# A change to a kernel

A Trainium2 kernel in raw Bass. Each change is traced through the code before it is run; then its result is given, and at the end why.

## The inputs

From the reference program:

~~~python
D_MODEL = 1024
BATCH = 1
SEQ = 512
DEPTH = 1
CHUNK = 64
N_PREV_CHUNKS = 8
HEAD_DIM = 64
N_HEADS_A = 8
REL_CLIP = 128
N_HEADS_B = 8
N_KV_B = 2
N_IDX_HEADS = 8
IDX_DIM = 64
TOPK_MAX = 256
Q_BLOCK = 128
ROPE_THETA = 500000.0
ROT_DIM = HEAD_DIM // 4
D_FF = 2816
EPS = 1e-6
WIDTH_A = N_HEADS_A * HEAD_DIM
WIDTH_B = N_HEADS_B * HEAD_DIM
WIDTH_KV_B = N_KV_B * HEAD_DIM
SPLIT_SIZES = (WIDTH_A, WIDTH_A, WIDTH_A,
               WIDTH_B, WIDTH_KV_B, WIDTH_KV_B,
               N_IDX_HEADS * IDX_DIM, IDX_DIM,
               N_IDX_HEADS,
               D_MODEL, D_MODEL)
D_IN = sum(SPLIT_SIZES)
N_MIXERS = 2
SB_HEADS = 16
SB_HEAD_DIM = D_MODEL // SB_HEADS
LRU_WIDTH = D_MODEL
LRU_BLOCKS = 16
LRU_BLOCK_W = LRU_WIDTH // LRU_BLOCKS
LRU_C = 8.0
CONV_W = 4
NORM_EPS = 1e-6
_drawn_inputs = setup_inputs
def setup_inputs(seed=0):
    out = dict(first_inputs(seed))
    for name, value in second_inputs(seed + 1).items():
        if name != "x":
            out[name + "_2"] = value
    return out
def setup_inputs(seed=0):
    import zlib
    import numpy as np
    out = dict(_drawn_inputs(seed))
    spreads = {}
    factors = {'n1_g': 4.362,
     'n2_g': 4.548,
     'rel_bias': 4.402,
     'n3_g': 6.512,
     'l0_ff1_norm_2': 6.249,
     'l0_mix_norm_2': 4.459,
     'l0_sb_q_norm_2': 8.0,
     'l0_sb_k_norm_2': 8.0,
     'l0_ff2_norm_2': 8.0}
    for name, (base, spread) in spreads.items():
        noise = np.random.default_rng([zlib.crc32(name.encode()), seed]).standard_normal(out[name].shape)
        drawn = base * np.exp(spread * noise) if base else spread * noise
        out[name] = __import__('jax').numpy.asarray(drawn.astype(out[name].dtype))
    for name, factor in factors.items():
        out[name] = (out[name] * factor).astype(out[name].dtype)
    return out
~~~

## The kernel

This version passes the check below. Parts that the changes do not touch are left out, as marked.

~~~python
from contextlib import ExitStack
import numpy as np
import concourse.bass as bass
from concourse import mybir
F32, F32R, BF16 = mybir.dt.float32, mybir.dt.float32r, mybir.dt.bfloat16
ACT, ALU = mybir.ActivationFunctionType, mybir.AluOpType
P = 128
TOK = 512
D = 1024
DT = D // P
FT = 2816 // P
QT = TOK // P
HD = 64
HEADS = 8
SB_HEADS = 16
# ... lines 16 to 21 left out
UK = 8
# ... lines 23 to 25 left out
PAIRS = SB_HEADS // 2
# ... lines 27 to 44 left out
KI, QI, KB, VB, QB, QA, KA, VA = range(8)
PROJ = [(KI, 0)] + [(QI, t) for t in range(4)] + [(what, t) for t in range(4) for what in (QA, KA, VA)] + [
    (KB, 0), (VB, 0), (QB, 0), (QB, 1), (QB, 2), (QB, 3)]
PROJ_ALONE = 8
ROPE = [n for n, (what, _) in enumerate(PROJ) if what in (KI, QI, KB, QB)]
VALUES = [n for n, (what, _) in enumerate(PROJ) if what in (VA, VB)]
QUERY = (QI, QB, QA)
STORED = {KI: 0, QI: 1, QA: 5, KA: 9, VA: 13, KB: 17, VB: 18, QB: 19}
AGAIN = (U_GATE + NSLOT - 1) // NSLOT * NSLOT
STREAM = [(0, 0), (1, 0)]
for _t in range(PAIRS - 1):
    STREAM += [(0, _t + 1), (1, _t + 1), (2, _t)]
STREAM += [(2, PAIRS - 1)]
LEAD = 3 * UK + 6
OUT_AT = [24, 25, 26, 27, 28, 30, 31, 32]
OUT_BANK = [6, 7, 6, 7, 3, 0, 5, 2]
OUT_FIRST = [6, 6, 6, 7]
AT_AGAIN = 29
# ... lines 63 to 71 stand in the diff
INDEX_AT = [place for place in ((3, 4), (4, 2), (5, 0), (5, 5), (6, 3), (7, 2)) for _ in range(2)]
ROUNDS = TOPK // 8
TOP_EACH = 2
STEPS = [(0, i, c) for c in range(4) for i in range(QT)] + [(1, i, c) for i in range(QT) for c in range(4)]
HALF = len(STEPS) // 2
HEADS_OF = [[(2 * c, 2 * c + 1) for c in range(4)], [(c, 4 + (c ^ 1)) for c in range(4)]]
GROUPS = 2 * QT
LAST_STEP = len(STEPS) + 1
BETWEEN = len(PROJ) - PROJ_ALONE + 2 * DT
def filled(t):
    first = (len(PROJ) - PROJ_ALONE) * UK
    if t < 0:
        return 0
    if t < 2 * HALF:
        return first * (t + 1) // (2 * HALF)
    return first + 2 * DT * UK * (t + 1 - 2 * HALF) // (2 * (LAST_STEP + 1 - HALF))
STARTS = [next(t for t in range(2 * LAST_STEP + 2) if filled(t) > UK * n) for n in range(BETWEEN)]
ENDS = [next(t for t in range(2 * LAST_STEP + 2) if filled(t) >= UK * (n + 1)) for n in range(BETWEEN)]
def turned_in(m):
    first = [PROJ_ALONE - 1] if m == 0 else []
    return first + [PROJ_ALONE + n for n in range(len(PROJ) - PROJ_ALONE)
# ... lines 93 to 100 left out
def build(nc, ctx, weights, consts, consts_b, ropes, rel, gain_cols, head_gains, x, out):
# ... lines 102 to 126 left out
    ident, mean_all = (const[:, n, :] for n in range(2))
    mean_head_r = place("const_r", [P, P], F32R)
    region = (fixed[0] + 511) // 512 * 512
    at = [region]
    h_hi = place("h_hi", [P, FT, TOK], F32R, at)
    h_lo = place("h_lo", [P, FT, TOK], F32R, at)
    scratch = place("scratch", [P, 7, TOK], F32, at)
    at = [region]
# ... lines 135 to 137 left out
    at = [region]
    qa = place("qa", [P, 2, TOK], F32, at)
    ka = place("ka", [P, 2, TOK], F32, at)
    va = place("va", [P, 2, QT, P], F32, at)
# ... lines 142 to 145 left out
    vb = place("vb", [P, QT, P], F32, at)
    mask = [place(f"mask{i}", [P, P * (i + 1)], F32, at) for i in range(QT)]
    at = [region + 25 * TOK * 4]
# ... lines 149 to 156 left out
    p_all = place("p_all", [P, 2, QT, TOK], F32, [over_ob[0]])
    qi = place("qi", [P, 4, TOK], F32, over_ob)
    ki = place("ki", [P, TOK], F32, over_ob)
    at = [region]
    gates = place("gates", [P, 2 * DT, TOK], F32, at)
    at = [region + 12 * TOK * 4]
# ... lines 163 to 166 left out
    wide = [P * (i + 1) for i in range(QT)]
    col = [wide[3] + wide[2], wide[3] + wide[2] + wide[0], wide[3], 0]
    long = [TOK - P * j for j in range(QT)]
    row = [0, long[0], long[0] + long[1] + long[3], long[0] + long[1]]
    turned = 3 * TOK
    SBW = sum(wide)
    at = [region]
    sb_q = [place(f"sb_q_{part}", [P, TOK], F32R, at) for part in ("hi", "lo")]
    sb_k = [place(f"sb_k_{part}", [P, TOK], F32R, at) for part in ("hi", "lo")]
    q_both = [place(f"q_both_{a}", [P, TOK], F32R, at) for a in range(2)]
    k_twice = [[place(f"k_{part}_twice_{a}", [P, TOK], F32R, at) for part in ("hi", "lo")] for a in range(2)]
    sb_v = place("sb_v", [P, QT, P], F32, at)
    so_hi = place("so_hi", [P, DT, TOK], F32R, at)
    so_lo = place("so_lo", [P, DT, TOK], F32R, at)
    sb_e = place("sb_e", [P, SBW], F32, at)
    sb_s = place("sb_s", [P, SBW], F32, at)
    sb_w = [place(f"sb_w_{a}", [P, SBW], F32, at) for a in range(2)]
    goes_on = place("goes_on", [P, SBW], F32, at)
    qk_sq = [[place(f"q_sq_{part}", [P, TOK], F32R, at) for part in ("hi", "lo")]]
    assert at[0] <= region + 2 * FT * TOK * 4
    at = [region + 2 * FT * TOK * 4 + 2 * TOK * 4]
    qk_sq += [[place(f"k_sq_{part}", [P, TOK], F32R, at) for part in ("hi", "lo")]]
    PS = ctx.enter_context(nc.psum_tensor("ps", [P, 8, TOK], F32))
    ps_flat = PS[:, :, :].rearrange("p b n -> p (b n)")
    names = """hi_done lo_done half_hi_done half_lo_done unit_done consts_in to_round_in gains_in head_gains_in rope_in bias_in cols_ready
# ... lines 192 to 199 left out
        qk_made qk_sq_done qk_sq_hi qk_sq_split qk_ms qk_ln qk_inv qk_normed qk_hi qk_split sv_made sv_turned sv_copied goes_on_made
        z_done abs_done e_done l_done sp_done sums_done lw_done
        w_done w_turned w_copied sb_pv so_hi_done so_lo_done x_part again_done stored""".split()
    S = {name: ctx.enter_context(nc.semaphore(name)) for name in names}
    raw_landed = [ctx.enter_context(nc.semaphore(f"raw_landed{s}")) for s in range(NSLOT)]
    stacked = [ctx.enter_context(nc.semaphore(f"stacked{a}")) for a in range(2)]
    x_landed = [ctx.enter_context(nc.semaphore(f"x_landed{k}")) for k in range(DT)]
    def evacuated_1(n):
        what, t = PROJ[n]
        if n in ROPE:
            return S["rope_cosed"], ROPE.index(n) + 1
        if n in VALUES:
            return S["v_made"], VALUES.index(n) + 1
# ... lines 213 to 219 left out
    def evacuated_2(n):
        c, t = STREAM[n]
        return (S["sv_made"], t + 1) if c == 2 else (S["qk_made"], 2 * t + c + 1)
    block = ctx.enter_context(nc.Block())
    @block.sync
    def _(sp):
# ... lines 226 to 234 left out
        load(2, 2)
        sp.dma_start(const[:, :, :], consts[:, 0:2]).then_inc(S["consts_in"], 16)
        sp.dma_start(to_round[:, :], consts[:, 3]).then_inc(S["to_round_in"], 16)
        load(3, 3)
        sp.dma_start(head_gain[:, 0:2], head_gains).then_inc(S["head_gains_in"], 16)
        with sp.Fori(1, U_PROJ // NSLOT) as it:
            for s in range(NSLOT):
                load_next(it, s)
        for n, (what, t) in enumerate(PROJ):
            sp.wait_ge(S["lo_done"], U_PROJ + n + 1 - NSLOT)
            s = (U_PROJ + n) % NSLOT
            sp.dma_start(raw[s][:, :, :], weights[U_PROJ + STORED[what] + t]).then_inc(raw_landed[s], 16)
        for u in range(U_GATE, AGAIN):
            sp.wait_ge(S["lo_done"], u + 1 - NSLOT)
            load(u, u % NSLOT)
        with sp.Fori(AGAIN // NSLOT, U_QKV // NSLOT) as it:
            for s in range(NSLOT):
# ... lines 252 to 257 stand in the diff
                    sp.wait_ge(S["z_done"], 2 * t - 1 + a)
# ... lines 259 to 265 stand in the diff
        for u in range(U_QKV // NSLOT * NSLOT, U_FFN4):
            n, s = u - U_QKV, u % NSLOT
            if n == 7 or n in range(10, 10 + 3 * PAIRS - 3, 3):
                stack((n - 7) // 3)
            sp.wait_ge(S["lo_done"], u + 1 - NSLOT)
            if n < 0:
                load(u, s)
            elif n < QKV_UNITS:
                c, t = STREAM[n]
                sp.dma_start(raw[s][:, :, :], weights[U_QKV + 3 * t + c]).then_inc(raw_landed[s], 16)
            elif n == AT_AGAIN:
                sp.dma_start(raw[s][:, :, :].rearrange("p (u k) c -> p u k c", u=4),
                             weights[U_SBO:U_SBO + 4, :, 6:8, :].rearrange("u p k c -> p u k c"))\
                    .then_inc(raw_landed[s], 16)
            else:
                sp.dma_start(raw[s][:, :, :], weights[U_SBO + OUT_AT.index(n)]).then_inc(raw_landed[s], 16)
        with sp.Fori(U_FFN4 // NSLOT, UNITS // NSLOT) as it:
# ... lines 283 to 285 left out
        for n in range(DT - 1):
            sp.wait_ge(S["x_updated"], DT * FFN_RES[3] + n + 1)
            sp.dma_start(out[:, n, :], X[:, n, :]).then_inc(S["stored"], 16)
        for e in range(2):
            sp.wait_ge(S["x_updated"], DT * FFN_RES[3] + DT + e)
            half = slice(TOK // 2 * e, TOK // 2 * (e + 1))
            sp.dma_start(out[:, DT - 1, half], X[:, DT - 1, half]).then_inc(S["stored"], 16)
        sp.wait_ge(S["stored"], 16 * (DT + 1))
    @block.gpsimd
    def _(pool):
        def rest(turn, s):
            pool.wait_ge(S["hi_done"], NSLOT * turn + (s + 1))
            nc.gpsimd.tensor_tensor(w_lo[s][:, :, :], raw[s][:, :, :], w_hi[s][:, :, :].bitcast(F32),
                                    ALU.subtract).then_inc(S["lo_done"], 1)
        pool.wait_ge(S["lo_done"], NSLOT)
        with pool.Fori(1, U_QKV // NSLOT) as it:
            for s in range(NSLOT):
# ... lines 303 to 312 stand in the diff
                rest(it, s)
        for s in range(UNITS % NSLOT):
            rest(UNITS // NSLOT, s)
    @block.tensor
    def _(pe):
        def unit(u, s, outs, tiles, before=None, start=True, stop=True, part=None, half=False):
            k0, k1 = part or (0, len(tiles))
            if k0 == 0 and half:
                pe.wait_ge(S["half_lo_done"], 1)
            elif k0 == 0:
                pe.wait_ge(S["lo_done"], u + 1)
            for k in range(k0, k1):
                if half and k == UK // 2:
                    pe.wait_ge(S["lo_done"], u + 1)
                hi, lo = tiles[k]
                if before:
                    before(k)
# ... lines 330 to 352 left out
        def bank_left(residuals, bank):
            at = LAST_BANK.index(bank) if residuals == FFN_RES[3] else DT - 4 + bank
            pe.wait_ge(S["x_updated"], DT * (residuals - 1) + at + 1)
        def ffn_up(n):
# ... lines 357 to 375 left out
            else:
                unit(0, 0, [0] * UK, xn, first_unit_waits(FFN_INPUT[n], FFN_STAT[n]))
                unit(1, 1, [1] * UK, xn, half=True)
# ... lines 379 to 383 left out
        def residual(u0, kinds, tiles, ready, freed, freed0):
            def body(it):
                for j in range(4):
                    pe.wait_ge(freed, 4 * it + (freed0 + j - 3))
                    for c, (k0, k1) in enumerate(kinds):
                        n_u = 4 * len(kinds)
                        at_unit = j * len(kinds) + c
                        unit(n_u * it + (u0 + at_unit), (u0 + at_unit) % NSLOT, [j] * (k1 - k0), tiles[k0:k1],
                             (lambda k, k0=k0: ready(k0 + k)) if j == 0 else None,
# ... lines 393 to 395 left out
        def ffn_down(n):
            def ready(k):
# ... lines 398 to 403 left out
            residual(FFN_BASE[n] + UP_UNITS, DOWN,
                     [(h_hi[:, k, :], h_lo[:, k, :]) for k in range(FT)], ready, freed, freed0)
        def index_scores(p):
# ... lines 407 to 414 left out
            for a in range(2):
                rows = slice(HD * a, HD * a + HD)
                pe.matmul(PS[:, index_bank(p) + a, 0:P * (i + 1)], qi[rows, t, P * i:P * (i + 1)],
                          ki[rows, 0:P * (i + 1)], start=True, stop=True).then_inc(S["idx_done"], 1)
        def projection_1():
            order = [(n, k) for n in range(PROJ_ALONE) for k in range(UK)]
            order[UK - 1:UK + 1] = [(1, 0), (0, UK - 1)]
            for n, k in order:
# ... lines 423 to 429 left out
                if (n, k) == (2, 2):
                    pe.wait_ge(S["wi_made"], 1)
                    for i in range(QT):
                        last = pe.transpose(PS[:, 6, 8 * i:8 * i + 8],
                                            scratch[HD:HD + HEADS, 6, P * i:P * (i + 1)],
                                            ident[HD:HD + HEADS, HD:HD + HEADS])
# ... lines 436 to 439 left out
        def turn_values_1(n):
            v = VALUES.index(n)
            pe.wait_ge(S["v_made"], v + 1)
            for i in range(QT):
                last = pe.transpose(PS[:, 7, P * i:P * (i + 1)], v_flat[:, P * i:P * (i + 1)], ident)
# ... lines 445 to 454 left out
        def scores(m):
# ... lines 456 to 463 left out
            for a in range(2):
                rows = slice(HD * a, HD * a + HD)
# ... lines 466 to 468 left out
        def turn_weights(n):
            br, i, c = STEPS[n]
            for a in range(2):
# ... lines 472 to 474 left out
                for j in range(i + 1):
                    last = pe.transpose(PS[:, 6 + a, P * j:P * (j + 1)],
                                        scratch[:, 2 * (n % 2) + a, P * j:P * (j + 1)], ident)
                last.then_inc(S["p_turned"], 1)
        def weigh_branch_a(c):
# ... lines 480 to 483 left out
            for j in range(QT):
                for a in range(2):
                    d = slice(HD * a, HD * a + HD)
# ... lines 487 to 489 left out
        def weigh_values(n):
            br, i, c = STEPS[n]
            group, e = divmod(n, 4)
            if br == 0:
                if e == QT - 1:
# ... lines 495 to 501 left out
            for j in range(i + 1):
                for a in range(2):
                    h = HEADS_OF[br][c][a]
                    cols, to = slice(HD * a, HD * a + HD), slice(HD * (h % 2), HD * (h % 2) + HD)
# ... lines 506 to 509 left out
        def attention_1():
            pe.wait_ge(S["relu_done"], 2 * len(INDEX))
            for m in range(LAST_STEP + 1):
# ... lines 513 to 516 left out
                if 1 <= m <= len(STEPS):
                    for n in turned_in(m - 1):
                        pe.wait_ge(S["v_copied"], VALUES.index(n) + 1)
# ... lines 520 to 542 left out
        def project(k0, k1):
            order = [*range(k0, k1)]
            if k0 == 0:
                order[UK - 1:UK + 1] = [UK, UK - 1]
            for g in order:
                n, k = divmod(g, UK)
                if k == 0 and n >= 2:
                    pe.wait_ge(*evacuated_2(n - 2))
                unit(U_QKV + n, (U_QKV + n) % NSLOT, [6 + n % 2] * UK, xn,
                     first_unit_waits(T_FFN3, S_FFN3) if n == 0 else None, part=(k, k + 1))
        def head_mean_square(t, c):
            pe.wait_ge(S["qk_sq_split"], 2 * t + c + 1)
            if t == 0 and c == 0:
                pe.wait_ge(S["x_updated"], DT * (FFN_RES[2] + 1))
            if t >= 2 and c == 0:
                pe.wait_ge(S["w_copied"], 2 * t - 2)
            pe.matmul(PS[:, 3 + c, :], mean_head_r[:, :], qk_sq[c][0][:, :], start=True, stop=False)
            pe.matmul(PS[:, 3 + c, :], mean_head_r[:, :], qk_sq[c][1][:, :], start=False, stop=True)\
              .then_inc(S["qk_ms"], 1)
        def turn_values(t):
            pe.wait_ge(S["sv_made"], t + 1)
            pe.wait_ge(S["w_copied"], 2 * t + 1)
            for i in range(QT):
                last = pe.transpose(PS[:, 4, P * i:P * (i + 1)], scratch[:, 6, P * i:P * (i + 1)], ident)
            last.then_inc(S["sv_turned"], 1)
        def stick_scores(h):
            t, a = divmod(h, 2)
            pe.wait_ge(stacked[a], 16 * 6 * (t + 1))
            if h:
                pe.wait_ge(S["lw_done"], h)
            for i in (3, 2, 0, 1):
                for part in k_twice[a]:
                    last = pe.matmul(ps_flat[:, col[i]:col[i] + wide[i]], q_both[a][:, P * i:P * (i + 1)],
                                     part[:, 0:wide[i]], start=(i > 0 and part is k_twice[a][0]),
                                     stop=(part is k_twice[a][1]), skip_group_check=True)
            last.then_inc(S["z_done"], 1)
        def turn_sticks(h, base):
            t, odd = divmod(h, 2)
            pe.wait_ge(S["w_done"], h + 1)
            if h == SB_HEADS - 1:
                pe.wait_ge(S["lw_done"], h + 1)
            elif odd:
                pe.wait_ge(S["sv_copied"], t + 1)
            elif t + 1 < PAIRS:
                pe.wait_ge(S["qk_ln"], 2 * t + 4)
            if not odd and t:
                pe.wait_ge(S["so_lo_done"], t)
            if h:
                pe.wait_ge(S["w_copied"], h)
            for i in range(QT):
                for j in range(i + 1):
                    to = base + row[j] + P * (i - j)
                    last = pe.transpose(ps_flat[:, to:to + P], sb_s[:, col[i] + P * j:col[i] + P * (j + 1)], ident)
            last.then_inc(S["w_turned"], 1)
        def weigh(t):
            pe.wait_ge(S["w_copied"], 2 * t + 2)
# ... lines 599 to 603 left out
            for j in range(QT):
                for a in range(2):
                    d = slice(HD * a, HD * a + HD)
                    last = pe.matmul(PS[d, 5, P * j:TOK], sb_v[:, j, d], sb_w[a][:, row[j]:row[j] + long[j]],
                                     start=(j == 0), stop=True, skip_group_check=True)
            last.then_inc(S["sb_pv"], 1)
        so = [(so_hi[:, k, :], so_lo[:, k, :]) for k in range(DT)]
        def out_part(n, k0, k1):
            whole = OUT_FIRST[n] if n < 4 else DT
            unit(U_QKV + OUT_AT[n], (U_QKV + OUT_AT[n]) % NSLOT, [OUT_BANK[n]] * whole, so[:whole],
                 lambda k: pe.wait_ge(S["so_lo_done"], k + 1), part=(k0, k1))
# ... lines 615 to 628 left out
                last.then_inc(S["again_done"], 1)
        def mixer_2():
            project(0, 2 * UK - 2)
            head_mean_square(0, 0)
            project(2 * UK - 2, 2 * UK + 5)
            head_mean_square(0, 1)
            project(2 * UK + 5, LEAD)
            for h in range(SB_HEADS):
                t, odd = divmod(h, 2)
                at = LEAD + 3 * UK * t
                stick_scores(h)
                if h:
                    turn_sticks(h - 1, turned)
                if h == 0:
                    project(at, at + 5)
                    head_mean_square(1, 0)
                    project(at + 5, at + 10)
# ... lines 646 to 668 stand in the diff
                    weigh(t - 1)
                    out_part(1, 4, 6)
# ... lines 671 to 691 stand in the diff
            pe.wait_ge(S["x_part"], 4)
            again(1, 0)
            pe.wait_ge(S["sv_copied"], PAIRS)
            again(2, 0)
            weigh(PAIRS - 1)
            out_part(5, 0, 3)
            out_part(4, 7, 8)
            again(0, 1)
            again(1, 1)
            again(2, 1)
            again(3, 0)
            out_part(5, 3, DT)
            out_part(6, 0, DT)
            out_part(7, 0, DT)
        pe.wait_ge(S["zeros_made"], 1)
        for _ in range(WARM):
            pe.matmul(PS[:, 7, :], zeros[:, 0:P], zeros[:, :], start=True, stop=True)
# ... lines 709 to 722 left out
    def _(act):
        def copy(dst, src):
            return nc.scalar.activation(dst, src, ACT.Copy)
        def round_weights(u, s, turn):
# ... lines 727 to 729 left out
            copy(w_hi[s][:, :, :], raw[s][:, :, :]).then_inc(S["hi_done"], 1)
# ... lines 731 to 764 left out
        def ffn_up(n):
            def tile(F, j, first=False):
                u = FFN_BASE[n] + 2 * F if isinstance(F, int) else None
                if first:
# ... lines 769 to 784 left out
                copy(h_hi[:, F, :], scratch[:, 2 + j, :]).then_inc(S["h_hi_done"], 1)
            tile(0, 0, first=True)
# ... lines 787 to 802 left out
        def projection_1():
# ... lines 804 to 807 left out
            for n in range(PROJ_ALONE):
# ... lines 809 to 811 left out
                if n == 1:
                    act.wait_ge(S["rope_added"], 1)
                    act.dma_start(ki[HD:P, :], ki[0:HD, :]).then_inc(S["ki_twice"], 16)
# ... lines 815 to 822 left out
        def copy_values(n):
            v = VALUES.index(n)
# ... lines 825 to 828 left out
            copy(dst, PS[:, 7, :].rearrange("p (i n) -> p i n", i=QT)).then_inc(S["v_copied"], 1)
        def round_group(g):
            act.wait_ge(S["pv_done"], g + 1 if g < QT else 4 * g - 8)
            if g < QT:
                dst, src = o_hi[0][:, g, :], PS[:, g % 2, :]
            else:
                dst = o_hi[1][:, :, P * (g - QT):P * (g - QT + 1)]
                src = PS[:, g % 2, :].rearrange("p (c n) -> p c n", c=4)
            copy(dst, src).then_inc(S["o_hi_done"], 1)
        def copy_turned(m):
# ... lines 839 to 841 left out
            W = P * (i + 1)
            if br == 0 and c:
                act.wait_ge(S["pv_done"], c)
            elif br == 1 and m - 1 > HALF:
                act.wait_ge(S["pv_done"], m - 1 - HALF + QT)
            for a in range(2):
# ... lines 848 to 852 left out
                copy(dst, src).then_inc(S["pt_copied"], 1)
        def attention_1():
            for m in range(LAST_STEP + 1):
                for t in (2 * m, 2 * m + 1):
                    if t in STARTS:
                        ahead(unit_between(STARTS.index(t)))
# ... lines 859 to 862 left out
                if m < len(STEPS):
                    W = P * (STEPS[m][1] + 1)
# ... lines 865 to 874 left out
        def merge():
# ... lines 876 to 880 left out
            for n in range(DT):
                ahead(U_GATE + 2 * DT + n)
                if n + 1 < DT:
                    sigmoids(n + 1)
                act.wait_ge(S["merged"], n + 1)
                copy(m_hi[:, n, :], scratch[:, 5 + n % 2, :]).then_inc(S["m_hi_done"], 1)
        def mixer_2():
            def head_square(t, c):
                act.wait_ge(S["qk_made"], 2 * t + c + 1)
                nc.scalar.activation(scratch[:, 4 + c, :], scratch[:, c, :], ACT.Square)\
                  .then_inc(S["qk_sq_done"], 1)
                if t:
                    act.wait_ge(S["qk_ms"], 2 * t + c - 1)
                act.wait_ge(S["qk_sq_done"], 2 * t + c + 1)
                copy(qk_sq[c][0][:, :], scratch[:, 4 + c, :]).then_inc(S["qk_sq_hi"], 1)
            def head_rms(t, c):
                act.wait_ge(S["qk_ms"], 2 * t + c + 1)
                nc.scalar.activation(scratch[:, 4 + c, :], PS[:, 3 + c, :], ACT.Ln, bias=eps_col[:, 0:1])\
                  .then_inc(S["qk_ln"], 1)
# ... lines 900 to 905 stand in the diff
                    act.wait_ge(S["sb_pv"], t)
                copy(sb_v[:, :, :], PS[:, 4, :].rearrange("p (i n) -> p i n", i=QT)).then_inc(S["sv_copied"], 1)
            def round_out(t):
                act.wait_ge(S["sb_pv"], t + 1)
                copy(so_hi[:, t, :], PS[:, 5, :]).then_inc(S["so_hi_done"], 1)
            def round_unit(n):
                u = U_QKV + n
                round_weights(u, u % NSLOT, u // NSLOT)
            act.preload_act_table_set("natural_log_exp_and_others")
            ahead(U_QKV)
            root_mean_square(S_FFN3)
            head_square(0, 0)
            ahead(U_QKV + 1)
            head_rms(0, 0)
# ... lines 920 to 925 stand in the diff
            for h in range(SB_HEADS):
                t, odd = divmod(h, 2)
                more = t + 1 < PAIRS
                act.wait_ge(S["z_done"], h + 1)
                if h:
                    act.wait_ge(S["sums_done"], QT * h)
                nc.scalar.activation(sb_e[:, :], ps_flat[:, 0:SBW], ACT.Abs).then_inc(S["abs_done"], 1)
                act.wait_ge(S["abs_done"], h + 1)
                nc.scalar.activation(sb_e[:, :], sb_e[:, :], ACT.Exp, scale=-1.0).then_inc(S["e_done"], 1)
                act.wait_ge(S["e_done"], h + 1)
                nc.scalar.activation(sb_e[:, :], sb_e[:, :], ACT.Ln, bias=one_col[:, 0:1]).then_inc(S["l_done"], 1)
                if not odd:
                    if more:
                        head_square(t + 1, 1)
                        head_rms(t + 1, 0)
                    if t:
                        round_out(t - 1)
# ... lines 943 to 958 stand in the diff
                if k == 2:
                    ahead(U_FFN4 - AHEAD)
                if k == 5:
                    ahead(U_FFN4 + 1 - AHEAD)
                tail(k, k % 2, MIX_RES[1], T_MIX2, S_MIX2)
        act.dma_start(gains[:, :, :], gain_cols).then_inc(S["gains_in"], 16)
        round_weights(0, 0, 0)
        act.wait_ge(S["gains_in"], 16)
        for k in range(DT):
            act.wait_ge(x_landed[k], 16)
            round_input(k, T_START)
        act.wait_ge(raw_landed[1], 16)
        copy(w_hi[1][:, 0:UK // 2, :], raw[1][:, 0:UK // 2, :]).then_inc(S["half_hi_done"], 1)
        copy(w_hi[1][:, UK // 2:UK, :], raw[1][:, UK // 2:UK, :]).then_inc(S["hi_done"], 1)
        for k in range(DT):
            if k == 3:
                round_weights(2, 2, 0)
# ... lines 976 to 992 left out
    def _(dve):
        def multiply(dst, p, q):
            return nc.vector.tensor_tensor(dst, p, q, ALU.mult)
        def scale_two(dst, p, scalar, q):
            return nc.vector.scalar_tensor_tensor(dst, p, scalar, q, ALU.mult, ALU.mult)
# ... lines 998 to 1007 left out
        def add_square(k, squares, stat):
# ... lines 1009 to 1011 left out
            nc.vector.tensor_tensor(ssq[:, :], ssq[:, :], squares, ALU.add).then_inc(S["ssq_done"], 1)
            if stat == S_FINAL:
                dve.wait_ge(S["sq2_done"], k + 1)
                nc.vector.tensor_tensor(scratch[:, 0, :], scratch[:, 0, :], scratch[:, 1, :], ALU.add)\
                    .then_inc(S["ssq2_done"], 1)
        def split_input(k, t):
            dve.wait_ge(S["xn_hi_done"], k + (DT * t + 1))
            nc.vector.scalar_tensor_tensor(xn_lo[:, k, :], X[:, k, :], gains[:, t, bass.ds(k, 1)],
                                           xn_hi[:, k, :].bitcast(F32), ALU.mult, ALU.subtract)\
                .then_inc(S["xn_lo_done"], 1)
        def ffn_up(n):
            def tile(F, j):
                u, f = 2 * F + FFN_BASE[n], F + FT * n
                dve.wait_ge(S["unit_done"], u + 1)
                multiply(scratch[:, j, :], PS[:, 2 * j, :], rstd[:, :]).then_inc(S["gate_scaled"], 1)
                dve.wait_ge(S["unit_done"], u + 2)
                multiply(scratch[:, 2 + j, :], PS[:, 2 * j + 1, :], rstd[:, :]).then_inc(S["up_scaled"], 1)
                dve.wait_ge(S["silu_done"], f + 1)
                dve.wait_ge(S["up_scaled"], f + 1)
                multiply(scratch[:, 2 + j, :], scratch[:, 2 + j, :], scratch[:, j, :]).then_inc(S["h_made"], 1)
# ... lines 1032 to 1048 left out
        def final_norms():
# ... lines 1050 to 1053 left out
            multiply(scratch[:, 4, :], PS[:, 5, :], scratch[:, 6, :]).then_inc(S["r1_made"], 1)
            dve.wait_ge(S["r1_made"], 2)
            multiply(scratch[:, 4, :], scratch[:, 4, :], scratch[:, 6, :]).then_inc(S["m2_scaled"], 1)
# ... lines 1057 to 1059 left out
            multiply(rstd[:, :], scratch[:, 5, :], scratch[:, 6, :]).then_inc(S["rstd_ready"], 1)
# ... lines 1061 to 1070 left out
        def update(k, bank, units, factor, r, t, stat, b):
            dve.wait_ge(S["unit_done"], units)
            nc.vector.scalar_tensor_tensor(X[:, k, :], PS[:, bank, :], factor, X[:, k, :],
                                           ALU.mult, ALU.add).then_inc(S["x_updated"], 1)
# ... lines 1075 to 1077 left out
        def evacuate(dst, bank, factor):
            if factor == 1.0:
                return multiply(dst, PS[:, bank, :], rstd[:, :])
            return scale_two(dst, PS[:, bank, :], factor, rstd[:, :])
        def evacuate_1(n):
            what, t = PROJ[n]
            bank = n % 4 if n < PROJ_ALONE else 2 + (n - PROJ_ALONE) % 2
            factor = HD ** -0.5 if what in QUERY else 1.0
            dve.wait_ge(S["unit_done"], U_PROJ + n + 1)
            if what == KI:
                r = slice(HD, HD + HEADS)
# ... lines 1089 to 1091 left out
            elif n in VALUES:
                v = VALUES.index(n)
# ... lines 1094 to 1100 left out
        def turn_by_angle(n, bank, factor):
            what, t = PROJ[n]
            k = ROPE.index(n)
            rows = slice(0, HD if what == KI else P)
            turned = {KI: ki[0:HD, :], QI: qi[:, t, :], KB: kb[:, :], QB: qb[:, t, :]}[what]
# ... lines 1106 to 1110 left out
            scale_two(turned, PS[rows, bank, :], factor, rope[rows, 0, :]).then_inc(S["rope_cosed"], 1)
# ... lines 1112 to 1117 left out
            nc.vector.tensor_tensor(turned, turned, scratch[rows, 4, :], ALU.subtract).then_inc(S["rope_added"], 1)
        def projection_1():
# ... lines 1120 to 1122 left out
            for n in range(2):
                multiply(rope[:, n, :], rope[:, n, :], rstd[:, :]).then_inc(S["tables_scaled"], 1)
# ... lines 1125 to 1137 left out
        def add_index(p):
            t, i = INDEX[p]
            W = P * (i + 1)
            for a in range(2):
# ... lines 1142 to 1147 left out
                if h == 0:
                    nc.vector.tensor_scalar(mask[i][:, :], relu, weight, None, ALU.mult)\
                        .then_inc(S["idx_added"], 1)
                else:
                    dve.wait_ge(S["idx_added"], 2 * p + 1 if a else 2 * (p - 3) + 2)
                    nc.vector.scalar_tensor_tensor(mask[i][:, :], relu, weight, mask[i][:, :],
                                                   ALU.mult, ALU.add).then_inc(S["idx_added"], 1)
# ... lines 1155 to 1157 left out
        def select(k):
# ... lines 1159 to 1166 left out
            if k % ROUNDS == ROUNDS - 1:
                dve.wait_ge(S["top_taken"], k + 1)
                nc.vector.tensor_scalar(mask[i][:, :], mask[i][:, :], TAKEN_BELOW, FAR, ALU.is_gt, ALU.mult)\
# ... lines 1170 to 1177 left out
        def add_bias(m):
            br, i, c = STEPS[m]
            W = P * (i + 1)
# ... lines 1181 to 1184 left out
            for a in range(2):
                add = bias[:, 2 * c + a, W - 1::-1] if br == 0 else mask[i][:, :]
# ... lines 1187 to 1189 left out
                nc.vector.tensor_tensor_reduce(scratch[:, 2 * (m % 2) + a, 0:W], PS[:, 4 + a, 0:W], add,
                                               -1.0, -FAR, ALU.add, ALU.min,
                                               row_neg_max[:, 2 * m + a:2 * m + a + 1]).then_inc(S["s_biased"], 1)
        def normalise(m):
            W = P * (STEPS[m][1] + 1)
# ... lines 1195 to 1200 left out
            for a in range(2):
                p = scratch[:, 2 * (m % 2) + a, 0:W]
                nc.vector.tensor_scalar(p, p, inv[:, a:a + 1], None, ALU.mult).then_inc(S["p_normed"], 1)
        def split_group(g):
            dve.wait_ge(S["o_hi_done"], g + 1)
            if g < QT:
                dst, hi, src = o_lo[0][:, g, :], o_hi[0][:, g, :], PS[:, g % 2, :]
            else:
                dst, hi = (part[1][:, :, P * (g - QT):P * (g - QT + 1)] for part in (o_lo, o_hi))
                src = PS[:, g % 2, :].rearrange("p (c n) -> p c n", c=4)
            nc.vector.tensor_tensor(dst, src, hi.bitcast(F32), ALU.subtract).then_inc(S["o_lo_done"], 1)
        def attention_1():
            taken = 0
            for m in range(LAST_STEP + 1):
# ... lines 1215 to 1226 left out
                for _ in range(TOP_EACH):
                    if taken < ROUNDS * (QT - 1):
# ... lines 1229 to 1233 left out
        def merge():
            for n in range(DT):
                b = 4 * (n % 2)
                dve.wait_ge(S["unit_done"], U_GATE + 2 * DT + n + 1)
                for g in range(2):
                    dve.wait_ge(S["gate_sig"], 2 * n + g + 1)
                    multiply(scratch[:, 3 + g, :], PS[:, b + g, :], gate(2 * n + g)).then_inc(S["branch_gated"], 1)
                dve.wait_ge(S["branch_gated"], 2 * n + 2)
                nc.vector.tensor_tensor(scratch[:, 5 + n % 2, :], scratch[:, 3, :], scratch[:, 4, :], ALU.add)\
                    .then_inc(S["merged"], 1)
                dve.wait_ge(S["m_hi_done"], n + 1)
                nc.vector.tensor_tensor(m_lo[:, n, :], scratch[:, 5 + n % 2, :], m_hi[:, n, :].bitcast(F32),
                                        ALU.subtract).then_inc(S["m_lo_done"], 1)
        def mixer_2():
            def make(t, c):
                n = STREAM.index((c, t))
                dve.wait_ge(S["unit_done"], U_QKV + n + 1)
                if c == 2:
                    if t:
                        dve.wait_ge(S["sv_turned"], t)
# ... lines 1254 to 1259 stand in the diff
                                        ALU.subtract).then_inc(S["qk_sq_split"], 1)
            def head_norm(t, c):
                dve.wait_ge(S["qk_inv"], 2 * t + c + 1)
                hi, lo = (part[:, :] for part in (sb_q, sb_k)[c])
                full = scratch[:, c, :]
                scale_two(full, full, head_gain[:, 2 + c:3 + c], scratch[:, 4 + c, :])\
                    .then_inc(S["qk_normed"], 1)
                dve.wait_ge(S["qk_normed"], 2 * t + c + 1)
                if t:
                    dve.wait_ge(stacked[0], 16 * 6 * t)
                    dve.wait_ge(stacked[1], 16 * 6 * t)
                nc.vector.tensor_copy(hi, full).then_inc(S["qk_hi"], 1)
                dve.wait_ge(S["qk_hi"], 2 * t + c + 1)
                nc.vector.tensor_tensor(lo, full, hi.bitcast(F32), ALU.subtract).then_inc(S["qk_split"], 1)
            def copy_sticks(h, base):
                dve.wait_ge(S["w_turned"], h + 1)
                if h >= 2:
                    dve.wait_ge(S["sb_pv"], h // 2)
                nc.vector.tensor_copy(sb_w[h % 2][:, :], ps_flat[:, base:base + SBW]).then_inc(S["w_copied"], 1)
            def sums_from_the_end(h):
                if h:
                    dve.wait_ge(S["w_turned"], h)
                dve.wait_ge(S["sp_done"], h + 1)
                for i in (3, 2, 0, 1):
                    e, s, g = (part[:, col[i]:col[i] + wide[i]][:, ::-1] for part in (sb_e, sb_s, goes_on))
                    nc.vector.tensor_tensor_scan(s, g, e, -FAR, ALU.mult, ALU.add).then_inc(S["sums_done"], 1)
                dve.wait_ge(S["sums_done"], QT * (h + 1))
                nc.vector.tensor_tensor(sb_s[:, :], ps_flat[:, 0:SBW], sb_s[:, :], ALU.subtract)\
                    .then_inc(S["lw_done"], 1)
            def split_out(t):
                dve.wait_ge(S["so_hi_done"], t + 1)
                nc.vector.tensor_tensor(so_lo[:, t, :], PS[:, 5, :], so_hi[:, t, :].bitcast(F32), ALU.subtract)\
                    .then_inc(S["so_lo_done"], 1)
            def add_first_part(n):
                dve.wait_ge(S["unit_done"], U_QKV + OUT_AT[n] + 1)
                nc.vector.tensor_tensor(X[:, n, :], PS[:, OUT_BANK[n], :], X[:, n, :], ALU.add)\
                    .then_inc(S["x_part"], 1)
            def update_from(k):
                if k < 3:
                    dve.wait_ge(S["again_done"], k + 1)
# ... lines 1300 to 1312 stand in the diff
            split_squares(0, 0)
            make(0, 1)
            split_squares(0, 1)
            head_norm(0, 0)
# ... lines 1317 to 1331 stand in the diff
                    make(t + 1, 1)
                else:
                    add_first_part(0)
                dve.wait_ge(S["l_done"], h + 1)
                nc.vector.scalar_tensor_tensor(sb_e[:, :], ps_flat[:, 0:SBW], 0.0, sb_e[:, :], ALU.max, ALU.add)\
                    .then_inc(S["sp_done"], 1)
                if not odd and more:
                    split_squares(t + 1, 1)
                sums_from_the_end(h)
                if not odd:
                    if t:
                        split_out(t - 1)
                    if more:
                        head_norm(t + 1, 0)
                        head_norm(t + 1, 1)
# ... lines 1347 to 1354 stand in the diff
                    add_first_part(3)
            copy_sticks(SB_HEADS - 1, 0)
            split_out(PAIRS - 1)
            for k in range(4):
                update(k, LAST_BANK[k], update_from(k), 1.0, MIX_RES[1], T_MIX2, None, k % 2)
            for k in range(4):
                tail(k, k % 2, T_MIX2, S_MIX2)
            for k in range(4, DT):
                update(k, LAST_BANK[k], update_from(k), 1.0, MIX_RES[1], T_MIX2, S_MIX2, k % 2)
        nc.vector.memset(zeros[:, :], 0.0).then_inc(S["zeros_made"], 1)
        nc.vector.memset(eps_col[:, :], EPS).then_inc(S["cols_ready"], 1)
        nc.vector.memset(one_col[:, :], 1.0).then_inc(S["cols_ready"], 1)
        zero_ssq(S_START)
        def first_rest(u):
            dve.wait_ge(S["hi_done"], u + 1)
            nc.vector.tensor_tensor(w_lo[u][:, :, :], raw[u][:, :, :], w_hi[u][:, :, :].bitcast(F32), ALU.subtract)\
                .then_inc(S["lo_done"], 1)
# ... lines 1372 to 1375 left out
        for half, done, signal in ((slice(0, UK // 2), S["half_hi_done"], S["half_lo_done"]),
                                   (slice(UK // 2, UK), S["hi_done"], S["lo_done"])):
            dve.wait_ge(done, 1 if signal is S["half_lo_done"] else 2)
            nc.vector.tensor_tensor(w_lo[1][:, half, :], raw[1][:, half, :], w_hi[1][:, half, :].bitcast(F32),
# ... lines 1380 to 1388 left out
        nc.vector.tensor_scalar(head_gain[:, 2:3], head_gain[:, 0:1], HD ** -0.5, None, ALU.mult)
        multiply(gains[:, T_FINAL, :], gains[:, T_FINAL, :], gains[:, G_FINAL, :])
# ... lines 1391 to 1403 left out
        for k in range(DT):
            dve.wait_ge(S["unit_done"], FFN_BASE[3] + UP_UNITS + len(DOWN) * (k + 1))
            halves = [slice(0, TOK)] if k < DT - 1 else [slice(0, TOK // 2), slice(TOK // 2, TOK)]
            for part in halves:
                nc.vector.scalar_tensor_tensor(X[:, k, part], PS[:, k % 4, part], 0.5, X[:, k, part],
                                               ALU.mult, ALU.add).then_inc(S["x_updated"], 1)
# ... lines 1410 to 1425 left out
def _mixer_units(w_in, w_a, w_b, w_out):
    width = HEADS * HD
    cut = np.cumsum([width, width, width, width, 2 * HD, 2 * HD, width, HD, HEADS, D])
    qa, ka, va, qb, kb, vb, qi, ki, wi, ga, gb = np.split(w_in, cut, axis=1)
    qb = qb.reshape(D, 2, 4, HD).transpose(0, 2, 1, 3).reshape(D, width)
    ki = np.pad(np.concatenate([ki, wi], axis=1), ((0, 0), (0, P - HD - HEADS)))
    proj = [_units(np.ascontiguousarray(w)) for w in (ki, qi, qa, ka, va, kb, vb, qb)]
    both = np.concatenate([_units(w_a), _units(w_b)], axis=2)
    gate = np.stack([_units(np.ascontiguousarray(ga)), _units(np.ascontiguousarray(gb))], axis=1)
    return proj + [gate.reshape(2 * DT, P, UK, P), both, _units(w_out)]
def _constants():
    rows, cols = np.arange(P)[:, None], np.arange(P)[None, :]
    head = (rows // HD == cols // HD)
    rot = HD // 4
    d = np.arange(P) % HD
# ... lines 1441 to 1443 left out
    consts = np.stack([rows == cols, np.full((P, P), 1.0 / D), swap, head / HD, -1.0 * upto,
# ... lines 1445 to 1489 left out
~~~

## The check

Each version is built for the chip and then run in the instruction-level simulator with its race detector on. The run must end, and the outputs must be finite and agree with the reference within bounds. A version can fail by a data race, a semaphore race, a deadlock, NaN or inf, wrong values, a read of memory that it has not written, or a refusal by the build. The simulator fills memory that was never written with NaN and refuses most reads of bytes that still belong to an earlier tile.

## Change 1, to the kernel above

~~~diff
--- before.py
+++ after.py
@@ -63,9 +63,11 @@
 PIECES = [[(0, 6), (1, 7)], [(2, 6), (3, 7)], [(4, 6), (5, 7)], [(7, 7)]]
 AGAIN_BANK = [6, 7, 4, 1]
 LAST_BANK = AGAIN_BANK + OUT_BANK[4:]
-BESIDE = [[3 * (h // 2) + 7] if h % 2 else [] for h in range(SB_HEADS - 2)] + [[27], [30]]
-BEHIND = [[]] + [[3 * (h // 2) + (8 if h % 2 else 6)] for h in range(1, SB_HEADS - 2)] + [[28, 29], [31]]
-AFTER_NORMS = [3 * t + 6 for t in range(1, PAIRS - 1)]
+ROUNDED = [[3 * (h // 2) + n for n in (7, 8, 9)] if h % 2 else [] for h in range(SB_HEADS - 2)]
+ROUNDED += [[28, 29], [30, 31]]
+ROUNDED[:2] = [[7], [8, 9]]
+AFTER_SUMS = {ROUNDED[h][0]: h for h in (*range(3, SB_HEADS - 2, 2), SB_HEADS - 2, SB_HEADS - 1)}
+AFTER_SQUARES = {3 * t + 8: t + 2 for t in range(PAIRS - 2)}
 QUARTER = HD // 8
 PARTNER = [*range(QUARTER, 2 * QUARTER), *range(QUARTER), *range(2 * QUARTER, 32)]
 INDEX = [(t, i) for t in range(4) for i in range(1, QT)]
@@ -252,6 +254,7 @@
                 load_next(it, s)
         def stack(t):
             order = [(0, 0), (1, 0), (0, 1), (1, 1)] if t == 0 else [(0, 0), (0, 1), (1, 0), (1, 1)]
+            shared = t == 0
             for c, a in order:
                 part = (sb_q, sb_k)[c]
                 if c == 0 and t:
@@ -259,7 +262,7 @@
                 rows = slice(HD * a, HD * a + HD)
                 for e, ready in ((0, S["qk_hi"]), (1, S["qk_split"])):
                     sp.wait_ge(ready, 2 * t + c + 1)
-                    for half in (e,) if c == 0 else range(2):
+                    for half in (e,) if c == 0 else (0,) if shared and a == 0 else range(2):
                         to = slice(HD * half, HD * half + HD)
                         dst = q_both[a] if c == 0 else k_twice[a][e]
                         sp.dma_start(dst[to, :].bitcast(F32), part[e][rows, :].bitcast(F32)).then_inc(stacked[a], 16)
@@ -303,10 +306,12 @@
                 rest(it, s)
         for u in range(U_QKV // NSLOT * NSLOT, U_FFN4):
             n = u - U_QKV
-            if n == 4:
-                pool.wait_ge(S["qk_split"], 2)
-            if n in AFTER_NORMS:
-                pool.wait_ge(S["qk_split"], 2 * AFTER_NORMS.index(n) + 6)
+            if n in (4, 7):
+                pool.wait_ge(S["qk_split"], 2 if n == 4 else 4)
+            if n in AFTER_SUMS:
+                pool.wait_ge(S["sums_done"], QT * (AFTER_SUMS[n] + 1))
+            if n in AFTER_SQUARES:
+                pool.wait_ge(S["qk_sq_split"], 2 * AFTER_SQUARES[n] + 1)
             rest(u // NSLOT, u % NSLOT)
         with pool.Fori(U_FFN4 // NSLOT, UNITS // NSLOT) as it:
             for s in range(NSLOT):
@@ -646,23 +651,23 @@
                     head_mean_square(1, 1)
                     project(at + 10, at + 14)
                 elif h == 1:
-                    project(at + 14, at + 20)
+                    project(at + 14, at + 21)
                     turn_values(t)
-                    project(at + 20, at + 26)
+                    project(at + 21, at + 27)
                 elif h == 2:
-                    project(at + 2, at + 5)
+                    project(at + 3, at + 6)
                     head_mean_square(t + 1, 0)
                     weigh(t - 1)
-                    project(at + 5, at + 8)
+                    project(at + 6, at + 9)
                     head_mean_square(t + 1, 1)
-                    project(at + 8, at + 10)
+                    project(at + 9, at + 12)
                 elif not odd and t + 1 < PAIRS:
-                    project(at, at + 4)
+                    project(at + 2, at + 6)
                     head_mean_square(t + 1, 0)
                     weigh(t - 1)
-                    project(at + 4, at + 5)
+                    project(at + 6, at + 7)
                     head_mean_square(t + 1, 1)
-                    project(at + 5, at + 10)
+                    project(at + 7, at + 12)
                 elif not odd:
                     pe.wait_ge(S["sv_made"], PAIRS)
                     out_part(1, 0, 4)
@@ -671,21 +676,20 @@
                     pe.wait_ge(S["x_part"], 1)
                     out_part(2, 0, 6)
                 elif t + 2 < PAIRS:
-                    project(at + 10, at + 17)
+                    project(at + 12, at + 19)
                     turn_values(t)
-                    project(at + 17, at + 24)
+                    project(at + 19, at + 26)
                 elif t + 1 < PAIRS:
-                    project(at + 10, at + 17)
+                    project(at + 12, at + 18)
+                    pe.wait_ge(S["sv_made"], PAIRS - 1)
+                    out_part(0, 0, 2)
                     turn_values(t)
-                    project(at + 17, at + 18)
-                    pe.wait_ge(S["sv_made"], PAIRS - 1)
-                    out_part(0, 0, 6)
+                    out_part(0, 2, 6)
                 else:
                     pe.wait_ge(S["x_part"], 2)
-                    out_part(3, 0, 4)
+                    out_part(3, 0, 7)
+                    out_part(4, 0, 7)
                     turn_values(t)
-                    out_part(3, 4, 7)
-                    out_part(4, 0, 7)
             pe.wait_ge(S["x_part"], 3)
             again(0, 0)
             turn_sticks(SB_HEADS - 1, 0)
@@ -900,6 +904,11 @@
                 act.wait_ge(S["qk_ln"], 2 * t + c + 1)
                 nc.scalar.activation(scratch[:, 4 + c, :], scratch[:, 4 + c, :], ACT.Exp, scale=-0.5)\
                   .then_inc(S["qk_inv"], 1)
+            def copy_even_sticks(t):
+                act.wait_ge(S["w_turned"], 2 * t + 1)
+                if t:
+                    act.wait_ge(S["sb_pv"], t)
+                copy(sb_w[0][:, :], ps_flat[:, turned:turned + SBW]).then_inc(S["w_copied"], 1)
             def copy_sticks_values(t):
                 act.wait_ge(S["sv_turned"], t + 1)
                 if t:
@@ -920,6 +929,10 @@
             head_square(0, 1)
             head_rms(0, 1)
             ahead(U_QKV + 2)
+            for e, ready in ((0, S["qk_hi"]), (1, S["qk_split"])):
+                act.wait_ge(ready, 2)
+                act.dma_start(k_twice[0][e][HD:P, :].bitcast(F32), sb_k[e][0:HD, :].bitcast(F32))\
+                    .then_inc(stacked[0], 16)
             head_square(1, 0)
             round_unit(5)
             round_unit(6)
@@ -943,16 +956,16 @@
                     if more:
                         head_rms(t + 1, 1)
                 else:
+                    copy_even_sticks(t)
+                early = len(ROUNDED[h]) if h == SB_HEADS - 1 else 1
+                for n in ROUNDED[h][:early]:
+                    round_unit(n)
+                if odd:
                     copy_sticks_values(t)
-                act.wait_ge(S["sums_done"], QT * (h + 1))
-                for n in BESIDE[h]:
+                for n in ROUNDED[h][early:]:
                     round_unit(n)
                 act.wait_ge(S["lw_done"], h + 1)
                 nc.scalar.activation(sb_s[:, :], sb_s[:, :], ACT.Exp).then_inc(S["w_done"], 1)
-                if odd and t + 2 < PAIRS:
-                    head_square(t + 2, 0)
-                for n in BEHIND[h]:
-                    round_unit(n)
             round_out(PAIRS - 1)
             round_unit(OUT_AT[7])
             for k in range(DT):
@@ -1254,6 +1267,13 @@
                     evacuate(scratch[:, 6, :], 6 + n % 2, 1.0).then_inc(S["sv_made"], 1)
                 else:
                     evacuate(scratch[:, c, :], 6 + n % 2, 1.0).then_inc(S["qk_made"], 1)
+            def square_and_split(t):
+                dve.wait_ge(S["qk_made"], 2 * t + 1)
+                multiply(scratch[:, 4, :], scratch[:, 0, :], scratch[:, 0, :]).then_inc(S["qk_sq_done"], 1)
+                dve.wait_ge(S["qk_ms"], 2 * t - 1)
+                dve.wait_ge(S["qk_sq_done"], 2 * t + 1)
+                nc.vector.tensor_copy(qk_sq[0][0][:, :], scratch[:, 4, :]).then_inc(S["qk_sq_hi"], 1)
+                split_squares(t, 0)
             def split_squares(t, c):
                 dve.wait_ge(S["qk_sq_hi"], 2 * t + c + 1)
                 nc.vector.tensor_tensor(qk_sq[c][1][:, :], scratch[:, 4 + c, :], qk_sq[c][0][:, :].bitcast(F32),
@@ -1300,13 +1320,6 @@
                 if k < 4:
                     dve.wait_ge(S["x_part"], k + 1)
                 return U_QKV + (AT_AGAIN if k == 3 else OUT_AT[4] if k < 3 else OUT_AT[k]) + 1
-            nc.vector.memset(goes_on[:, :], 1.0).then_inc(S["goes_on_made"], 1)
-            dve.wait_ge(S["goes_on_made"], 1)
-            for i in range(QT):
-                skip = 1 if i == 0 else 0
-                first = col[i] + P * i - 1 + skip
-                nc.vector.tensor_scalar(goes_on[:, first:first + P - skip], ident[:, skip:P], -1.0, 1.0,
-                                        ALU.mult, ALU.add).then_inc(S["goes_on_made"], 1)
             dve.wait_ge(S["rstd_ready"], S_FFN3 + 1)
             dve.wait_ge(S["cols_ready"], 3)
             make(0, 0)
@@ -1317,15 +1330,24 @@
             head_norm(0, 1)
             make(1, 0)
             split_squares(1, 0)
+            nc.vector.memset(goes_on[:, :], 1.0).then_inc(S["goes_on_made"], 1)
+            dve.wait_ge(S["goes_on_made"], 1)
+            for i in range(QT):
+                skip = 1 if i == 0 else 0
+                first = col[i] + P * i - 1 + skip
+                nc.vector.tensor_scalar(goes_on[:, first:first + P - skip], ident[:, skip:P], -1.0, 1.0,
+                                        ALU.mult, ALU.add).then_inc(S["goes_on_made"], 1)
             zero_ssq(S_MIX2)
             dve.wait_ge(S["goes_on_made"], 1 + QT)
             for h in range(SB_HEADS):
                 t, odd = divmod(h, 2)
                 more = t + 1 < PAIRS
-                if h:
+                if h and not odd:
                     copy_sticks(h - 1, turned)
                 if odd and more:
                     make(t, 2)
+                    if h == 1:
+                        make(t + 2, 0)
                 elif odd:
                     add_first_part(2)
                 elif more:
@@ -1347,8 +1369,9 @@
                     else:
                         add_first_part(1)
                 elif t + 2 < PAIRS:
-                    make(t + 2, 0)
-                    split_squares(t + 2, 0)
+                    if h > 1:
+                        make(t + 2, 0)
+                    square_and_split(t + 2)
                 elif more:
                     make(t + 1, 2)
                 else:
~~~

### Trace

1. Hunks in order.
   - Constants: `BESIDE`, `BEHIND`, `AFTER_NORMS` become `ROUNDED`, `AFTER_SUMS`, `AFTER_SQUARES`.
   - SP `stack`: at t=0, a=0, k_twice is written only to half 0.
   - Pool: new waits on `qk_split`, `sums_done`, `qk_sq_split`.
   - PE `mixer_2`: new project ranges; `out_part(0)`, `out_part(3)`, `out_part(4)` (banks 6, 7, 3) move around `turn_values` (bank 4).
   - ACT: new `copy_even_sticks` (reads from column 1536, writes sb_w[0], increments `w_copied`); two DMAs into k_twice[0]; rounding reordered; a `sums_done` wait and `head_square(t + 2, 0)` removed.
   - DVE: `square_and_split`; goes_on set-up later; `make(2, 0)` earlier at h=1; `copy_sticks` only at even h.

2. Stack count. Does `stacked[0]` still reach 96 for t=0? SP gives two DMAs for q (c=0, a=0) and two for k (half 0, e=0,1). ACT gives two. Six times 16 is 96, and `stick_scores(0)` waits for 96, the full sum. Both ACT DMAs wait for `qk_hi` and `qk_split` at 2, so sb_k is written first. `head_norm(1, c)` waits 96 on both semaphores before overwriting sb_k. SP's t=1 write to k_twice[0] follows its wait on `z_done` 1. This closes.

3. `w_copied` now has two incrementers: ACT for even sticks, DVE for odd. Can a value be met by the wrong one? Copy h waits `w_turned` h+1, and `turn_sticks(h)` has `pe.wait_ge(S["w_copied"], h)`. Copy 1 therefore follows copy 0, and so on to 15, so each value has one source. sb_w[0] is rewritten only after `sb_pv` t, the end of `weigh(t - 1)`.

4. Squares. For t>=2, DVE makes the (t,0) square and ACT the (t,1) square. At h=3 the (3,0) increment must follow ACT's (2,1) increment. DVE's `head_norm(2, 1)` at h=2 waited `qk_inv` 6, which lies behind that square. ACT's (3,1) square waits `qk_made` 8, made after DVE finished (3,0). The tensor_copy into qk_sq[0] waits `qk_ms` 2t-1, the end of the previous matmul read. scratch[:, 4] was last read by `head_norm(t-1, 0)`, closed by its `qk_normed` wait. Ordered.

5. PE ranges and evacuation. LEAD is 30. h=0 runs 30 to 43; h=1 runs 44 to 56. Group 56 is unit 7, k=0, and waits `evacuated_2(5)`, `qk_made` 5. DVE issues `make(2, 0)` directly after `make(0, 2)` at h=1, with unit 5 finished at group 47, so no cycle. h=2 (at=54) runs 57 to 65; h=3 runs 66 to 79; h=4 (at=78) runs 80 to 89; h=12 ends at 185 and h=13 runs 186 to 191. The ranges join without a gap or overlap.

6. Could the Pool waits block PE? Unit 8 waits `qk_sq_split` 5, which DVE gives at h=1; PE first needs unit 8 at group 64, in h=2 after both mean squares. Unit 10 waits `sums_done` 16 (h=3) and is first used at h=4. Unit 11 waits `qk_sq_split` 7 (end of h=3) and is used from group 88, h=4. Unit 25 waits sums of h=13 and is used at h=14. Unit 28 waits `sums_done` 60, DVE's h=14, and is used at h=15. No cycle appears. NSLOT and the waits in `round_weights` are left out; with four slots, unit 31 needs unit 27 finished, which the longer `out_part(3, 0, 7)` gives before ACT's value copy.

7. goes_on: the memset and four tensor_scalars now precede `dve.wait_ge(S["goes_on_made"], 1 + QT)`, still ahead of the first scan. This closes.

8. Banks of the turned sticks. `turned = 3 * TOK` = 1536 and SBW = 128+256+384+512 = 1280, so columns 1536 to 2815: all of banks 3 and 4 and half of bank 5. ACT's new `copy(sb_w[0][:, :], ps_flat[:, turned:turned + SBW])` reads them during odd h, after that head's Abs, Exp and Ln. Which PE writes to 3, 4, 5 may meet it? `turn_values` has `pe.wait_ge(S["w_copied"], 2 * t + 1)`. `head_mean_square` waits `w_copied` 2t-2 and `weigh` waits 2t+2. `turn_sticks(h)` waits for `w_copied` h, and at h=1 to 13 the other work writes banks 6 and 7 or, in `stick_scores`, 0 to 2. Those hold.

9. h=15 on PE, new order: `stick_scores(15)`, `turn_sticks(14, turned)`, wait `x_part` 2, `out_part(3, 0, 7)`, `out_part(4, 0, 7)`, then `turn_values(7)`. OUT_BANK[4] is 3, so part 4 writes `PS[:, 3, :]`. Stick 14 turned into banks 3 to 5 just before it. Formerly `turn_values(7)` stood in front of part 4 and its wait for `w_copied` 15 held bank 3 until stick 14 was copied. Now that wait comes behind.

10. Does another wait of part 4 imply copy 14? `so_lo_done` up to 7 comes from `split_out(6)`, DVE at h=14, and `turn_sticks(14)` had already waited for it. `lo_done` of unit 28 needs ACT's rounding at h=14 (`ROUNDED[14] = [28, 29]`) and Pool's `sums_done` 60, also h=14. `x_part` 2 is `add_first_part(1)`, DVE at h=14. Unit 27, for part 3, is rounded at ACT's h=13. ACT issues copy 14 only in h=15, after `z_done` 16 and three activations. Nothing in that set follows the copy. `again`, `weigh(7)` and `turn_values(7)` all come later in PE order.

11. The consequence: ACT reads bank 3 for sb_w[0] while the PE matmul of part 4 may write the same bank, with no semaphore between them. The Trainium skill's PSUM page says a TensorE write against a ScalarE read of one bank and quadrant is a collision that the hardware does not arbitrate. In time, seven k-tiles of part 3 may cover ACT's activations or may not, but duration is no ordering. If part 4 wins, stick 14's weights are also overwritten.

12. Weighing: the shared semaphores, the split DMA count and the moved units are ordered. The one open access is part 4 into bank 3 against ACT's copy of stick 14, unordered on every schedule and visible to a race detector. No deadlock is found that would stop the run before h=15. The forecast is a data race on PSUM bank 3.

Verdict before the run: it fails with a data race (chance of passing: 5 in 100).

### Result

The version failed with a data race.

~~~text
PsumBankConflict: PSUM bank conflict (core 0): Activation READ(ps) and the earlier PE WRITE(ps) both use PSUM bank 3, partitions 0-31, and nothing orders them: the earlier instruction is PE instruction #7532 and engine Activation is only synchronized with PE instructions through #7506.
Prior Instruction I-5730 :  PE Matmult out=[dt.float32@ps_set+1536:[[4096, 128], [1, 512]]] in=[dt.float32r@so_lo_115_set+512:[[4096, 128], [1, 512]], dt.float32r@w_hi3_64_set+128:[[1024, 128], [1, 128]]] start_tensor_calc=False stop_tensor_calc=False tile_size=(128, 128) tile_position=(0, 0) 
Current Instruction I-8464 : ACT Activation wait:S[sb_pv]>=7 out=[dt.float32@sb_w_0_118_set:[[1280, 128], [1, 1280]]] in=[dt.float32@ps_set+1536:[[4096, 128], [1, 1280]], 0, 1, 0] func=ActivationFunctionType.Copy  update:S[w_copied]++1
~~~

## Trying a fix

Steps 9 to 11 found this fault. PE #7532 writes `ps_set+1536`, bank 3, for `out_part(4, 0, 7)`; Activation I-8464 reads from the same column into `sb_w_0` and knows PE only through #7506. Part 4 needs a wait for `w_copied` 15, formerly supplied by `turn_values(7)`.

~~~diff
--- before.py
+++ after.py
@@ -689,4 +689,5 @@
                     pe.wait_ge(S["x_part"], 2)
                     out_part(3, 0, 7)
+                    pe.wait_ge(S["w_copied"], SB_HEADS - 1)
                     out_part(4, 0, 7)
                     turn_values(t)
~~~

Copy 14 raises `w_copied` to 15, so part 4 can write bank 3 only after ACT's read. The copy needs `z_done` 16, `w_turned` 15 and `sb_pv` 7, all from PE instructions ahead of the new wait, so no cycle appears. Part 3 uses bank 7 and may stay in front. The remaining risk is a fault later in the tail or in left-out lines that this error hid; the printed waits for banks 0 to 7 there hold. Chance of passing: 88 in 100.

The patched version passed the check.

The run confirms that the wait before part 4 removes the error and that no other fault stood behind it in the simulator; the patched version was not run on a chip. The patch cures the fault. It gives up only running part 4 before or beside ACT's copy of stick 14, which bank 3 never allowed; the reordering stays. By the printed waits, putting `turn_values(t)` back between the two parts would also order this pair (not run).

## Why change 1 failed

The rule that decides the case is in the Trainium skill's PSUM page: a PE write and a ScalarE read of one bank and quadrant must be ordered, and the hardware does not arbitrate. Before the change, the wait for the stick copy inside `turn_values(t)` stood ahead of part 4 and protected the bank. If the two overlap on a chip, it reports an error and reads go wrong; an earlier matmul also overwrites stick 14 (not run).

The trace in hindsight. The forecast was right, with the real cause. Steps 8 to 11 decided it, and they hold: the span of banks 3 to 5, `OUT_BANK[4]` as 3, the wait at 15 now behind part 4, and no other wait implying copy 14. Recounted: 1536 + 1280 = 2816, so the last column is 2815; `so_lo_done` 7 and `sums_done` 60 both belong to h=14; the project ranges join from 30 to 191. Step 2 is wrong in one detail: only the second of ACT's two DMAs stands behind the `qk_split` wait, and the first waits for `qk_hi` at 2 alone. That is enough, since the first reads only the hi part of sb_k. Step 6 rests on a guess where it says "with four slots", since NSLOT is left out. The patched version, whose only difference is the added wait, settles in the simulator the doubts about the shared `w_copied`, the split `stacked[0]` count and the Pool waits; no chip run shows them.

To carry over. When PE work is reordered around a call that begins with a wait, check every buffer and PSUM bank that the wait protected, not only the one the call itself writes. Here the wait inside `turn_values` for bank 4 also guarded part 4's write to bank 3.
